# A change to a kernel

A Trainium2 kernel in raw Bass for eight cores. Each change is traced through the code before it is run; then its result is given, and at the end why.

## The inputs

From the reference program:

~~~python
D_MODEL = 4096
BATCH = 1
SEQ = 8192
DEPTH = 1
PLE_DIM = 256
HEAD_DIM = 64
ATTN_WIDTH = D_MODEL // 2
N_Q_HEADS = ATTN_WIDTH // HEAD_DIM
GQA_GROUP = 8
N_KV_HEADS = N_Q_HEADS // GQA_GROUP
KV_WIDTH = N_KV_HEADS * HEAD_DIM
WINDOW = 128
BLOCK = 128
POOL_WINDOWS = (2, 4, 8, 16)
N_POOL_GROUPS = 4
POOL_WIDTH = D_MODEL // 2
POOL_GROUP_DIM = POOL_WIDTH // N_POOL_GROUPS
IN_WIDTH = ATTN_WIDTH + 2 * KV_WIDTH + POOL_WIDTH + 2 * D_MODEL
D_FF = 11008
CONV_WIDTH = 3
RMS_EPS = 1e-6
MASK_VALUE = -1e30
kernel_name = "hybrid_swa_sink_pool_convffn_ple"
def setup_inputs(seed: int = 0) -> dict:
    key = jax.random.key(seed)
    ks = jax.random.split(key, 24)
    f32 = jnp.float32
    def w(k, shape, fan_in):
        return jax.random.normal(k, shape, f32) * (fan_in ** -0.5)
    def gain(k, n):
        return 1.0 + 0.05 * jax.random.normal(k, (DEPTH, n), f32)
    return {
        "x": jax.random.normal(ks[0], (BATCH, SEQ, D_MODEL), f32),
        "p": jax.random.normal(ks[1], (DEPTH, BATCH, SEQ, PLE_DIM), f32),
        "norm_mix_pre": gain(ks[2], D_MODEL),
        "w_in": w(ks[3], (DEPTH, D_MODEL, IN_WIDTH), D_MODEL),
        "attn_sinks": jax.random.normal(ks[4], (DEPTH, N_Q_HEADS), f32),
        "w_pool": w(ks[5], (DEPTH, N_POOL_GROUPS, POOL_GROUP_DIM, POOL_GROUP_DIM), POOL_GROUP_DIM),
        "pool_scale": 1.0 + 0.1 * jax.random.normal(ks[6], (DEPTH, POOL_WIDTH), f32),
        "w_branch_attn": w(ks[7], (DEPTH, ATTN_WIDTH, D_MODEL), ATTN_WIDTH),
        "w_branch_pool": w(ks[8], (DEPTH, POOL_WIDTH, D_MODEL), POOL_WIDTH),
        "w_out": w(ks[9], (DEPTH, D_MODEL, D_MODEL), D_MODEL),
        "norm_mix_post": gain(ks[10], D_MODEL),
        "norm_ffn_pre": gain(ks[11], D_MODEL),
        "w_up": w(ks[12], (DEPTH, D_MODEL, 2 * D_FF), D_MODEL),
        "conv_w": w(ks[13], (DEPTH, CONV_WIDTH, 2 * D_FF), CONV_WIDTH),
        "conv_b": 0.01 * jax.random.normal(ks[14], (DEPTH, 2 * D_FF), f32),
        "w_down": w(ks[15], (DEPTH, D_FF, D_MODEL), D_FF),
        "norm_ffn_post": gain(ks[16], D_MODEL),
        "norm_ple_gate": gain(ks[17], D_MODEL),
        "w_ple_gate": w(ks[18], (DEPTH, D_MODEL, D_MODEL), D_MODEL),
        "w_ple": w(ks[19], (DEPTH, PLE_DIM, D_MODEL), PLE_DIM),
        "norm_ple_post": gain(ks[20], D_MODEL),
    }
~~~

## The kernel

This version passes the check below. Parts that the changes do not touch are left out, as marked.

~~~python
import numpy as np
from contextlib import ExitStack
import concourse.bass as bass
import concourse.mybir as mybir
from concourse.bass_utils import run_bass_kernel_spmd
F32 = mybir.dt.float32
BF16 = mybir.dt.bfloat16
AF = mybir.ActivationFunctionType
ALU = mybir.AluOpType
D = 4096
NCH = 32
DFF = 11008
NFF = 86
TOK = 1024
NE = 1026
# ... lines 16 to 19 left out
EO = HALO - 2
# ... lines 21 to 26 left out
EPS = 1e-6
# ... lines 28 to 36 stand in the diff
def kf(ks, f):
# ... lines 38 to 44 left out
def plans():
# ... lines 46 to 59 left out
    dn = [[(k, 2 * g + j) for k in do for j in (0, 1)] for g in range(16)]
# ... lines 61 to 67 left out
def nblocks(name):
    return BLOCKS.get(name, 8)
def slab_table():
    seq, at, pos = [], {}, {}
# ... lines 72 to 74 left out
        pos[name] = p0 + n
# ... lines 76 to 110 left out
def GATE_ORDER(f):
    return ("ga", "ya", "gp", "yp") if f > 0 else ("ga", "gp", "ya", "yp")
def bank_table():
# ... lines 114 to 138 left out
    for j in range(NFF):
        put(("up", j, 0))
        put(("up", j, 1))
    out["total"] = tuple(n)
    return out
SLABS, AT = slab_table()
GRP = bank_table()
def end_of(key):
    n = {"k": 4, "u": 4, "pw": 2, "q": 4, "ga": 4, "gp": 4, "ya": 2, "yp": 2, "pg": 4, "pl": 1, "dn": 22, "up": 8,
         "o": 4}[key[0]]
    if key in (("o", 0), ("o", 1)):
        return AT[("o", 0)] + 8
# ... lines 151 to 180 stand in the diff
    if stage == "q" and f >= 1:
        return [5 * (f - 1) + j for j in slot_of(i)]
    if stage == "ga" and f == 0:
        return [75 + j for j in slot_of(i)] + ([80] if i == 3 else [])
    return []
def down_slab(g, pos):
    return AT[("dn", g)] + pos // 4
def build_nc():
    nc = bass.Bass("TRN2", target_bir_lowering=False)
    P = plans()
    uo, do = up_order(), down_order()
    def din(name, shape, dt=F32):
        return nc.dram_tensor(name, list(shape), dt, kind="ExternalInput").ap()
    def dscr(name, shape, dt=F32):
        return nc.dram_tensor(name, list(shape), dt, kind="Internal").ap()
    xT = din("xT", [NCH, 128, NH])
    pT_in = din("pT", [2, 128, TOK])
    wd = {n: din(n, [len(b) // nblocks(n), 128, 128 * nblocks(n)]) for n, b in P.items()}
    wv_d = din("wv", [8, 128, 1024])
# ... lines 200 to 207 left out
    out_d = nc.dram_tensor("out", [NCH, 128, TOK], F32, kind="ExternalOutput").ap()
# ... lines 209 to 213 left out
    a_d = dscr("a_scr", [NFF, 128, TOK], BF16)
    st = ExitStack()
    with st:
        def sb(name, shape, dt):
            return st.enter_context(nc.sbuf_tensor("sb_" + name, list(shape), dt))
        def sem(name):
            return st.enter_context(nc.semaphore("s_" + name))
# ... lines 221 to 227 stand in the diff
        pscale = sb("pscale", [128, 16], F32)
        esink = sb("esink", [128, 16], F32)
        invc = sb("invc", [128, 4, 18], F32)
        mask = sb("mask", [128, 2, 512], BF16)
        maskt = sb("maskt", [128, 4], BF16)
        ones_b = sb("ones_b", [128, 128], BF16)
        ones_f = sb("ones_f", [128, 128], F32)
        ones64 = sb("ones64", [128, 64], BF16)
        epst = sb("epst", [128, 1], F32)
        rstd_b = sb("rstd_b", [128, NH], F32)
# ... lines 238 to 249 left out
        SL = NE * 4
# ... lines 251 to 253 left out
        O_PO = O_AT + 16 * SZ_E
# ... lines 255 to 264 left out
        SGA = [av(O_SG, NE, F32), av(O_T, NE, F32)]
        SGP = [av(O_SG + 4104, NE, F32), av(O_T + 4104, NE, F32)]
# ... lines 267 to 269 left out
        wvt = avs(O_PO, 8, 1024, BF16)
# ... lines 271 to 274 left out
        O_S = NCH * SZ_E
        r1s = avs(O_S, 2, NE, F32)
        sqc = avs(O_S + 2 * SL, 2, NE, F32)
        accs = av(O_S + 4 * SL, NE, F32)
# ... lines 279 to 282 left out
        O_AH = NRES * 2048
        ah = avs(0, NRES, TOK, BF16)
# ... lines 285 to 290 left out
        sqe = avs(O_AH + 24576, 2, TOK, F32)
        acce = av(O_AH + 32768, TOK, F32)
        h2 = avs(0, NCH, TOK, BF16)
        O_F = 65536
# ... lines 295 to 299 left out
        sqf = avs(O_F + 13 * 4096, 2, TOK, F32)
        accf = av(O_F + 15 * 4096, TOK, F32)
# ... lines 302 to 308 stand in the diff
        s_kdup = sems("kd_dup", 4)
        s_mst = sems("mst_out", 2)
        s_land = sems("chunk_in", 32)
        s_xr = sems("xr_in", 10)
        s_rr = sems("rr_in", 9)
        s_xst = sems("x_out", 10)
        s_rst = sems("r_out", 2)
        s_ao = sems("a_out", 2)
        s_ring = sems("ring_in", 8)
        s_pe = sem("slab_used")
        s_pesq = sem("squares_summed")
        s_pev = sem("v_summed")
# ... lines 321 to 327 stand in the diff
        s_v = sem("v_act")
        s_exp = sem("exp_act")
        s_den = sem("den_act")
        s_sig = sem("sigmoid_act")
        s_rcopy = sem("r_copy_act")
# ... lines 333 to 339 stand in the diff
        s_kd = sem("kd_dve")
        s_mx = sem("mx_dve")
        s_msk = sem("mask_dve")
        s_at = sem("at_dve")
        s_mgd = sem("merged_dve")
        s_x = sem("x_dve")
        s_conv_done = sem("conv_dve")
# ... lines 347 to 362 stand in the diff
        def bank3(key):
# ... lines 364 to 382 left out
        def pair_done(e, key):
            q, n = PAIR[key]
            e.wait_ge(s_pair[q], n)
        stream = [(g, k) for g in range(16) for k in range(NRES, NFF)]
        a_stored = {}
        for n, i in enumerate(j for j in uo if not NDIR <= j < NRES):
# ... lines 389 to 392 left out
        def up_index(i):
# ... lines 394 to 400 stand in the diff
                if n > 1:
# ... lines 402 to 408 left out
            def chunk(s0, ns, b0, npc, pw, rhs, before=None):
                for i in range(ns):
# ... lines 411 to 419 left out
                    mm.then_inc(s_pe, 1)
# ... lines 421 to 449 left out
            def values(n):
# ... lines 451 to 459 left out
                if n == 4:
                    t.wait_ge(s_free[1], GRP[("pw", 15)][1])
# ... lines 462 to 478 left out
            for i in range(4):
# ... lines 480 to 491 left out
                mm.then_inc(s_pe, 1)
# ... lines 493 to 499 stand in the diff
                    t.wait_ge(s_kd, 2)
                co = 256 * (i % 2)
                m = 128 if i < 9 else 2
                for k in range(NCH):
                    mm = t.matmul(out=ps[0:m, b, co:co + 256], lhsT=h0[k][:, T0 + 128 * i:T0 + 128 * i + m],
                                  rhs=wvt[k // 4][:, (k % 4) * 256:(k % 4 + 1) * 256], start=(k == 0),
# ... lines 506 to 508 left out
            def pool_maps(gi):
                t.wait_ge(s_mx, 4 * gi + 4)
# ... lines 511 to 513 left out
                for j in range(4):
# ... lines 515 to 524 left out
                    if j % 2:
                        mm.then_inc(s_pe, 1)
# ... lines 527 to 566 left out
            for i in range(8):
                w = slab(AT[("o", 0)] + i)
                for q in range(8):
                    k, f = 4 * i + q // 2, q % 2
                    if f == 0:
                        if k < 30:
                            t.wait_ge(s_land[k], 16)
# ... lines 574 to 578 left out
                mm.then_inc(s_pe, 1)
# ... lines 580 to 583 left out
            t.wait_ge(s_acc, 31)
# ... lines 585 to 593 left out
            for i in range(8):
                w = slab(AT[("up", 0)] + i)
                for q in range(8):
# ... lines 597 to 602 left out
                    if q == 7:
                        mm.then_inc(s_pe, 1)
# ... lines 605 to 616 left out
            for g in range(16):
# ... lines 618 to 621 left out
                for pos, k in enumerate(do):
                    if pos % 4 == 0:
                        w = slab(down_slab(g, pos))
# ... lines 625 to 628 left out
                    else:
                        a = ah[k]
                        if g == 0:
                            if k < NDIR:
                                t.wait_ge(s_land[k % 32], 16 * down_land(k))
                            else:
                                t.wait_ge(s_prod, up_index(k) + 1)
                    for j in range(2):
                        if pos == 0:
                            bd[j] = take_pair(("d", 2 * g + j))
                        q = 2 * (pos % 4) + j
                        for h in range(2):
                            mm = t.matmul(out=ps[:, bd[j] + h, :], lhsT=w[:, q * 128:(q + 1) * 128],
                                          rhs=a[:, h * 512:(h + 1) * 512], start=(pos == 0), stop=(pos == NFF - 1))
                    if pos % 4 == 3 or pos == NFF - 1:
                        mm.then_inc(s_pe, 1)
            t.wait_ge(s_acc, 62)
            pair_done(t, ("d", 28))
# ... lines 647 to 653 left out
            for i in range(12):
                w = slab(AT[("pg", 0)] + i)
                for q in range(8):
# ... lines 657 to 662 left out
                    if q == 7:
                        mm.then_inc(s_pe, 1)
                    if f == 2:
# ... lines 666 to 668 left out
                                          start=(k == 0), stop=(k == 31))
# ... lines 670 to 676 stand in the diff
                for k in range(2):
                    q = 2 * f + k
                    for h in range(2):
                        mm = t.matmul(out=ps[:, b0 + h, :], lhsT=w[:, q * 128:(q + 1) * 128],
                                      rhs=pTt[k][:, h * 512:(h + 1) * 512], start=(k == 0), stop=(k == 1))
                mm.then_inc(s_pe if f == 2 else s_pepl, 1)
            for f in range(3, 32):
                b0 = take_pair(("g", f))
                run(chunk(AT[("pg", f)], 4, b0, 2, 512, lambda k, h: h2[k][:, h * 512:(h + 1) * 512]))
                b0 = take_pair(("p", f))
                run(chunk(AT[("pl", f)], 1, b0, 2, 512, lambda k, h: pTt[k][:, h * 512:(h + 1) * 512]))
            t.wait_ge(s_acc, 93)
            pair_done(t, ("p", 31))
            pair_done(t, ("g", 31))
            pair_done(t, ("p", 30))
            pair_done(t, ("g", 30))
            for h in range(2):
# ... lines 694 to 725 stand in the diff
                        a.wait_ge(s_pesq, c - 1)
                    a.activation(out=sqh[c % 2], in_=xh[c % 4], func=AF.Square).then_inc(s_sq, 1)
            a.wait_ge(s_pe, 4)
            a.wait_ge(s_const, 4)
# ... lines 730 to 738 stand in the diff
                    a.wait_ge(s_pev, i // 2 + 1)
# ... lines 740 to 743 left out
                a.activation(out=vt[i][0:m, :], in_=ps[0:m, b, 256 * (i % 2):256 * (i % 2) + 256], func=AF.Copy,
                             scale=rstdT[0:m, i:i + 1]).then_inc(s_v, 1)
            def pool_maps(gi):
# ... lines 747 to 753 stand in the diff
                    if f == 0:
                        a.wait_ge(s_small, 32)
                    p = GRP[("pw", f)][0]
# ... lines 757 to 764 stand in the diff
                for n in att_slots(stage, f, i):
# ... lines 766 to 776 left out
                    if n < 80:
# ... lines 778 to 785 left out
                        else:
                            a.activation(out=s2(Ex), in_=ps[:, b0:b0 + 2, 0:4], func=AF.Exp,
# ... lines 788 to 794 stand in the diff
            nsig = [0]
# ... lines 796 to 802 stand in the diff
                    set_done(a, (s, f))
                    dst = (SGA if s == "ga" else SGP)[f % 2]
                    a.activation(out=dst, in_=dst, func=AF.Sigmoid).then_inc(s_sig, 1)
                if (s, f) == ("ga", 0):
                    attention("ga", 0, 3)
            for f in range(30):
                for s in GATE_ORDER(f):
                    gate(s, f)
            for s, f in (("ga", 30), ("gp", 30), ("ga", 31), ("gp", 31), ("ya", 30), ("yp", 30), ("ya", 31), ("yp", 31)):
                gate(s, f)
            def result(stage, f, src, copy, sq, acc, split, freed):
                if f >= 2 or stage:
                    a.wait_ge(s_rst[f % 2], 16 * (16 * stage + f // 2))
                a.activation(out=split(copy[f % 2]), in_=src, func=AF.Copy).then_inc(s_rcopy, 1)
                if f == 0:
                    a.activation(out=split(acc), in_=src, func=AF.Square).then_inc(freed, 1)
                    return
# ... lines 820 to 838 stand in the diff
                    if p >= 2:
# ... lines 840 to 843 left out
            sqrt(rstd_b[:, 1024:1026], ps[:, bank3(("up", 0, 0)), 400:402]).then_inc(s_sqrt, 1)
# ... lines 845 to 848 left out
                a.activation(out=gact[j % 2], in_=cv[0], func=AF.Gelu_apprx_tanh).then_inc(s_gelu, 1)
# ... lines 850 to 869 stand in the diff
                    p = (8 * i + q) // 3
                    a.wait_ge(s_x, 32 + p + 1)
                    a.activation(out=h2[p], in_=xr2[p % 9], func=AF.Copy, scale=gains[:, 4, p:p + 1]).then_inc(s_h, 1)
# ... lines 873 to 877 left out
            def sigmoid(f):
                pair_done(a, ("g", f))
                a.activation(out=SG[f % 3], in_=SG[f % 3], func=AF.Sigmoid).then_inc(s_sig, 1)
            def square3(f):
                pair_done(a, ("p", f))
                if f == 0:
                    a.activation(out=accf, in_=r3s[0], func=AF.Square).then_inc(s_rsq, 1)
                    return
                if f >= 3:
                    a.wait_ge(s_acc, 62 + f - 2)
# ... lines 888 to 935 stand in the diff
                                    op0=ALU.mult).then_inc(s_h0, 1)
# ... lines 937 to 939 left out
            def kd_chunk(f, b0):
                v.wait_ge(s_pe, 4 * f + 4)
                for hf in range(2):
                    j, p0 = 2 * f + hf, 64 * hf
                    v.memset(ap=kd[j][:, NH:KW], constant=0.0)
# ... lines 945 to 959 stand in the diff
                                op=ALU.mult).then_inc(s_free[GRP[("u", f)][0]], 1)
                set_done(v, ("u", f))
                cur, width, i = ut, 1, 0
                while width < POOL_WINDOWS[gi]:
                    dst = su[i % 2]
                    link(v.tensor_tensor(out=dst[:, 2 * width - 1:NU], in0=cur[:, 2 * width - 1:NU],
                                         in1=cur[:, width - 1:NU - width], op=ALU.add))
                    cur = dst
# ... lines 968 to 970 left out
                if f >= 6:
                    v.wait_ge(s_pe, AT[("pw", (f - 6) // 4)] + 2)
                link(v.scalar_tensor_tensor(out=mx[m], in0=cur[:, 18:NU], scalar=1.0 / POOL_WINDOWS[gi],
                                            in1=ut[:, 18:NU], op0=ALU.mult, op1=ALU.subtract))
                link(v.tensor_tensor(out=cur[:, 18:36], in0=cur[:, 18:36], in1=invc[:, gi, :], op=ALU.mult))
# ... lines 976 to 984 stand in the diff
                        m = n - 1
# ... lines 986 to 999 left out
                        ins.then_inc(s_msk, 1)
# ... lines 1001 to 1023 stand in the diff
                p = GRP[(s, f)][0]
                dst = (SGA if s in ("ga", "ya") else SGP)[q]
                if s[0] == "g":
                    nsig[0] += 1
                    sig_n[(s, f)] = nsig[0]
                    v.tensor_tensor(out=s3(dst), in0=psum3((s, f)), in1=s3(rstd_b[:, EO:EO + NE]),
                                    op=ALU.mult).then_inc(s_free[p], 1)
                    if (s, f) == ("ga", 0):
                        attention("ga", 0, 3)
                    return
                v.wait_ge(s_sig, sig_n[("ga" if s == "ya" else "gp", f)])
                v.tensor_tensor(out=s3(dst), in0=s3(dst), in1=psum3((s, f)), op=ALU.mult).then_inc(s_free[p], 1)
                if s == "yp":
                    set_done(v, ("ya", f))
                    set_done(v, ("yp", f))
                    if f < 30:
                        if f >= 2:
                            v.wait_ge(s_mst[q], 16 * (f // 2))
                        v.tensor_tensor(out=MST[q], in0=SGA[q], in1=SGP[q], op=ALU.add).then_inc(s_mgd, 1)
                    else:
                        v.tensor_tensor(out=merged[f], in0=SGA[q], in1=SGP[q], op=ALU.add).then_inc(s_mgd, 1)
                    v.wait_ge(s_mgd, f + 1)
            for f in range(30):
                for s in GATE_ORDER(f):
# ... lines 1048 to 1055 stand in the diff
            def residual(base, p, X, R, gi, w):
                link(v.scalar_tensor_tensor(out=R, in0=R, scalar=gains[:, gi, p:p + 1], in1=rstd_b[:, 0:w], op0=ALU.mult,
# ... lines 1058 to 1064 stand in the diff
                    residual(0, p, xr1[p % 10], rr1[p % 9], 1, NE)
# ... lines 1066 to 1068 left out
            def conv(j, val):
                i = uo[j]
                f = NFF + i if val else i
                u, d = ug[val], cv[val]
                v.wait_ge(s_pe, end_of(("up", j)) - (0 if val or j == 0 else 4))
                p = GRP[("up", j, val)][0]
                if j >= 1:
                    v.wait_ge(s_conv_done, 2 * j - 1 + val)
                v.tensor_tensor(out=s3(u), in0=psum3(("up", j, val)), in1=s3(rstd_b[:, 0:NE]),
                                op=ALU.mult).then_inc(s_free[p], 1)
# ... lines 1079 to 1085 left out
                v.scalar_tensor_tensor(out=d, in0=u[:, 0:TOK], scalar=convp[:, f, 0:1], in1=d, op0=ALU.mult,
                                       op1=ALU.add).then_inc(s_conv_done, 1)
                if val:
                    v.wait_ge(s_conv_done, 2 * j + 2)
                    v.wait_ge(s_gelu, j + 1)
                    if NDIR <= i < NRES:
                        dst = ah[i]
                    else:
# ... lines 1094 to 1096 left out
                        dst = aout[n % 2]
                    v.tensor_tensor(out=dst, in0=d, in1=gact[j % 2], op=ALU.mult).then_inc(s_prod, 1)
                    v.wait_ge(s_prod, j + 1)
            out_no = {i: n for n, i in enumerate(x for x in uo if not NDIR <= x < NRES)}
            v.wait_ge(s_conv, 16)
            conv(0, 0)
# ... lines 1103 to 1118 stand in the diff
                    p = (8 * i + q) // 3
# ... lines 1120 to 1125 left out
            def ple_gate(f):
                v.wait_ge(s_pe, end_of(("pg", f)) if f >= 3 else AT[("pg", 0)] + 12)
# ... lines 1128 to 1131 left out
            def ple_prod(f):
                if f < 2:
                    v.wait_ge(s_pepl, f + 1)
                else:
                    v.wait_ge(s_pe, AT[("pl", max(f, 3))] + 1 if f >= 3 else AT[("pl", 0)] + 1)
                v.wait_ge(s_sig, 64 + f + 1)
                if f >= 2:
                    v.wait_ge(s_rst[f % 2], 16 * (32 + f // 2))
                    v.wait_ge(s_rsq, f - 1)
                else:
                    v.wait_ge(s_rst[f % 2], 16 * 32)
                v.tensor_tensor(out=s2(r3s[f % 2]), in0=s2(SG[f % 3]), in1=psum2(("p", f)),
# ... lines 1144 to 1158 stand in the diff
            for p in range(NCH):
# ... lines 1160 to 1162 left out
        def counted(nbufs):
            n, out = {}, {}
            for ps_, nb in enumerate(nbufs):
# ... lines 1166 to 1169 left out
        XR, RR = counted((10, 9, 9)), counted((9, 8, 7))
# ... lines 1171 to 1173 left out
        def rr_wait(e, pass_no, p):
            b, n = RR[(pass_no, p)]
            e.wait_ge(s_rr[b], n)
        XS = counted((10, 9, 9))
# ... lines 1178 to 1219 stand in the diff
                    y.wait_ge(s_h0, c - 3)
                y.dma_start(out=xh[c % 4], in_=xT[c]).then_inc(s_xh[c % 4], 16)
            y.dma_start(out=gains[:].rearrange("p a b -> p (a b)"), in_=gains_d).then_inc(s_gain, 16)
# ... lines 1223 to 1229 stand in the diff
            y.wait_ge(s_rstd, 1)
# ... lines 1231 to 1243 left out
            def dup(j):
                p0 = 64 * (j % 2)
                y.wait_ge(s_kd, j + 1)
# ... lines 1247 to 1272 stand in the diff
                            y.wait_ge(s_pe, AT[("ya", 30)])
                        y.wait_ge(s_mst[c % 2], 16 * (c // 2 + 1))
                        y.dma_start(out=merged[c], in_=mg_d[c]).then_inc(s_land[c], 16)
            r_stored = counted_r()
            def load_xr(pass_no, p):
                nb, bufs = ((10, xr1), (9, xr2), (9, xr3))[pass_no]
                src = (xT, x1_d, x2_d)[pass_no][p]
                if pass_no == 0:
                    src = src[:, EO:EO + NE]
                if pass_no == 1:
                    src = src[:, 2:NE]
# ... lines 1284 to 1291 left out
                b, _ = XR[(pass_no, p)]
                y.dma_start(out=bufs[p % nb], in_=src).then_inc(s_xr[b], 16)
            def load_rr(pass_no, p):
# ... lines 1295 to 1299 left out
                src = R_d[p] if pass_no == 0 else R_d[p][:, 0:TOK]
                b, _ = RR[(pass_no, p)]
                y.dma_start(out=bufs[p % nb], in_=src).then_inc(s_rr[b], 16)
# ... lines 1303 to 1317 left out
            def store_x(pass_no, p):
                y.wait_ge(s_x, 32 * pass_no + p + 1)
                src = ((xr1, 10), (xr2, 9), (xr3, 9))[pass_no]
                dst = (x1_d, x2_d, out_d)[pass_no][p]
                b, _ = XS[(pass_no, p)]
                y.dma_start(out=dst, in_=src[0][p % src[1]]).then_inc(s_xst[b], 16)
            def after_chunk(pass_no, p):
# ... lines 1325 to 1328 left out
                if p >= 2 and p - 2 + nx < NCH:
# ... lines 1330 to 1336 stand in the diff
                    store_r(0, 1)
# ... lines 1338 to 1340 left out
                    load_xr(0, (i - 60) // 4)
# ... lines 1342 to 1348 stand in the diff
            def store_a(j):
                i = uo[j]
                if not NDIR <= i < NRES:
                    y.wait_ge(s_prod, j + 1)
                    q = nst[0] % 2
                    nst[0] += 1
# ... lines 1355 to 1362 stand in the diff
                n = ringpos[0]
# ... lines 1364 to 1369 left out
                if n >= 8:
                    g0, k0 = stream[n - 8]
                    y.wait_ge(s_pe, down_slab(g0, do.index(k0)) + 1)
# ... lines 1373 to 1380 stand in the diff
                        stored_a(y, pos)
                        y.dma_start(out=ah[pos], in_=a_d[pos]).then_inc(s_land[pos % 32], 16)
                    if g == 0 and 50 <= pos < 56:
                        if pos == 50:
                            y.wait_ge(s_prod, NFF)
                        load_stream()
                    if k >= NRES:
                        load_stream()
                    if g == 15 and k >= NRES:
                        i = (pos - NRES) // 2
                        if pos == NRES:
                            y.wait_ge(s_pe, down_slab(15, NRES - 1) + 1)
                        if i < 9 and (pos - NRES) % 2 == 0:
                            load_xr(1, i)
                        elif i < 8:
                            load_rr(1, i)
# ... lines 1397 to 1403 stand in the diff
            def tail_loads(f):
                if 20 <= f < 29:
# ... lines 1406 to 1418 stand in the diff
                after_chunk(2, p)
# ... lines 1420 to 1429 left out
        s_pepw = sem("pool_map_summed")
        s_pepl = sem("ple_summed")
# ... lines 1432 to 1460 left out
def make_in_maps(inp, cores=range(N_CORES)):
    f = lambda a: np.ascontiguousarray(np.asarray(a, dtype=np.float32))
    P = plans()
# ... lines 1464 to 1475 left out
    wpool = f(inp["w_pool"])[0]
    wpcat = np.concatenate([wpool[g] for g in range(4)], 1)
    wv = w_in[:, COL_V:COL_V + 256].reshape(8, 4, 128, 256).transpose(0, 2, 1, 3).reshape(8, 128, 1024)
    shared = dict(
# ... lines 1480 to 1483 left out
        wpool=_pack(wpcat, P["wpool"]), wout=_pack(f(inp["w_out"])[0], P["wout"]),
        wup=_pack(f(inp["w_up"])[0], P["wup"]), wdn=_pack(f(inp["w_down"])[0], P["wdn"]),
# ... lines 1486 to 1491 left out
    for c in cores:
# ... lines 1493 to 1495 left out
        pos = np.arange(c * TOK - 2, c * TOK + 16)
# ... lines 1497 to 1510 left out
~~~

## The check

Each version is built for the chip and then run in the instruction-level simulator with its race detector on. The run must end, and the outputs must be finite and agree with the reference within bounds. A version can fail by a data race, a semaphore race, a deadlock, NaN or inf, wrong values, a read of memory that it has not written, or a refusal by the build. The simulator fills memory that was never written with NaN and refuses most reads of bytes that still belong to an earlier tile.

## Change 1, to the kernel above

~~~diff
--- before.py
+++ after.py
@@ -28,9 +28,7 @@
 N_CORES = 8
 POOL_WINDOWS = (2, 4, 8, 16)
 ARENA = 172032
-N_STG = 4
-N_BF = 6
-LOOK = 4
+N_BF = 14
 NRES = 66
 NDIR = 33
 NSTREAM = NFF - NRES
@@ -151,30 +149,6 @@
     if key == ("pg", 0):
         return AT[key] + 12
     return AT[key] + n
-def cast_engine(s):
-    name = SLABS[s][0]
-    if name in ("wu", "wpool", "wup"):
-        return "act"
-    return "act" if s % 2 else "dve"
-def use_table():
-    uses = []
-    for s in range(len(SLABS)):
-        uses.append(("w", s, cast_engine(s)))
-        i = s - AT[("k", 1)] - LOOK
-        if 0 <= i < 4:
-            uses.append(("v", 2 * i, "act"))
-            uses.append(("v", 2 * i + 1, "dve"))
-        if s == AT[("pg", 0)] + LOOK:
-            uses.append(("p", 0, "act"))
-            uses.append(("p", 1, "act"))
-    n = {"act": 0, "dve": 0}
-    done, of = [], {}
-    for u, (kind, i, eng) in enumerate(uses):
-        n[eng] += 1
-        done.append((eng, n[eng]))
-        of[(kind, i)] = u
-    return uses, done, of
-USES, CAST_N, USE_OF = use_table()
 def slot_of(i):
     return (0,) if i == 0 else (1,) if i == 1 else (2,) if i == 2 else (3, 4)
 def att_slots(stage, f, i):
@@ -221,7 +195,6 @@
         def sems(name, n):
             return [sem(f"{name}{i}") for i in range(n)]
         arena = sb("arena", [128, ARENA // 2], BF16)
-        stg = [sb(f"stg{i}", [128, 1024], F32) for i in range(N_STG)]
         wbf = [sb(f"wbf{i}", [128, 1024], BF16) for i in range(N_BF)]
         gains = sb("gains", [128, 6, NCH], F32)
         convp = sb("convp", [128, 172, 4], F32)
@@ -302,7 +275,9 @@
         pTt = avs(O_F + 18 * 4096, 2, TOK, BF16)
         xr3 = avs(O_F, 9, TOK, F32)
         rr3 = avs(O_F + 19 * 4096, 7, TOK, F32)
-        s_stg = sems("stg_in", N_STG)
+        s_w = sems("slab_in", N_BF)
+        s_wv = sems("wv_in", 8)
+        s_p = sems("p_in", 2)
         s_xh = sems("xh_in", 4)
         s_gain, s_conv, s_small, s_sink, s_mask = (sem(n) for n in ("gain_in", "conv_in", "small_in", "sink_in", "mask_in"))
         s_rsrow, s_rsT = sem("rstd_row_out"), sem("rstdT_in")
@@ -321,7 +296,6 @@
         s_pes = sem("scores_summed")
         s_pepv = sem("pv_summed")
         s_penorm = sem("norm_summed")
-        s_cact = sem("cast_act")
         s_sq = sem("square_act")
         s_sqrt = sem("sqrt_act")
         s_esink = sem("esink_act")
@@ -333,7 +307,6 @@
         s_rsq = sem("r_square_act")
         s_h = sem("h_act")
         s_gelu = sem("gelu_act")
-        s_cdve = sem("cast_dve")
         s_const = sem("const_dve")
         s_h0 = sem("h0_dve")
         s_rstd = sem("rstd_dve")
@@ -347,16 +320,13 @@
         s_prod = sem("prod_dve")
         s_r3 = sem("r3_dve")
         s_chain = sem("chain_dve")
-        s_acc = sem("acc_pool")
+        s_acc = sem("acc_dve")
         s_free = sems("set_read", 2)
         s_pair = sems("pair_read", 4)
         def s3(ap):
             return ap.rearrange("p (h n) -> p h n", h=3)
         def s2(ap):
             return ap.rearrange("p (h n) -> p h n", h=2)
-        def wait_cast(e, u):
-            eng, n = CAST_N[u]
-            e.wait_ge(s_cact if eng == "act" else s_cdve, n)
         def set_done(e, key):
             p, n = GRP[key]
             e.wait_ge(s_free[p], n)
@@ -394,7 +364,7 @@
             return uo.index(i)
         def tensor(t):
             def slab(s):
-                wait_cast(t, USE_OF[("w", s)])
+                t.wait_ge(s_w[s % N_BF], 16 * (s // N_BF + 1))
                 return wbf[s % N_BF]
             def take(key):
                 p, n = GRP[key]
@@ -493,7 +463,7 @@
             t.wait_ge(s_sqrt, 1)
             run(chunk(AT[("k", 1)], 4, 0, 3, NHP, lambda k, h: h0[k][:, h * NHP:(h + 1) * NHP]))
             for q in range(8):
-                wait_cast(t, USE_OF[("v", q)])
+                t.wait_ge(s_wv[q], 16)
             for i in range(10):
                 b = (6, 6, 7, 7, 3, 3, 4, 4, 5, 5)[i]
                 if i == 4:
@@ -670,7 +640,7 @@
                         mm.then_inc(s_pesq, 1)
             t.wait_ge(s_sqrt, 5)
             for q in range(2):
-                wait_cast(t, USE_OF[("p", q)])
+                t.wait_ge(s_p[q], 16)
             w = slab(AT[("pl", 0)])
             for f in range(3):
                 b0 = take_pair(("p", f))
@@ -694,32 +664,9 @@
                 mm = t.matmul(out=ps[:, h, :], lhsT=ones_f[:], rhs=accf[:, h * 512:(h + 1) * 512], start=True, stop=True)
             mm.then_inc(s_penorm, 1)
         def scalar(a):
-            nxt = [0]
-            def cast_to(s):
-                while nxt[0] < len(USES) and (USES[nxt[0]][0] != "w" or USES[nxt[0]][1] <= s):
-                    u = nxt[0]
-                    kind, i, eng = USES[u]
-                    nxt[0] += 1
-                    if eng != "act":
-                        continue
-                    a.wait_ge(s_stg[u % N_STG], 16 * (u // N_STG + 1))
-                    if kind == "w":
-                        if i >= N_BF:
-                            a.wait_ge(s_pe, i - N_BF + 1)
-                        w = 128 * nblocks(SLABS[i][0])
-                        dst, src = wbf[i % N_BF][:, 0:w], stg[u % N_STG][:, 0:w]
-                    elif kind == "v":
-                        dst, src = wvt[i], stg[u % N_STG][:]
-                    else:
-                        a.wait_ge(s_pe, AT[("pg", 0)])
-                        dst, src = pTt[i], stg[u % N_STG][:]
-                    a.activation(out=dst, in_=src, func=AF.Copy).then_inc(s_cact, 1)
-            def step(s):
-                cast_to(s + LOOK)
             def sqrt(dst, src):
                 return a.activation(out=dst, in_=src, func=AF.Sqrt, bias=epst[:])
             for i in range(4):
-                step(i)
                 for c in range(8 * i, 8 * i + 8):
                     a.wait_ge(s_xh[c % 4], 16 * (c // 4 + 1))
                     if c >= 2:
@@ -730,9 +677,6 @@
             sqrt(s3(rstd_b[:, 0:NH]), ps[:, 0:3, 0:NHP]).then_inc(s_sqrt, 1)
             a.wait_ge(s_sink, 16)
             a.activation(out=esink[:], in_=esink[:], func=AF.Exp).then_inc(s_esink, 1)
-            for i in range(4):
-                step(4 + i)
-            step(8)
             a.wait_ge(s_rsT, 32)
             for i in range(10):
                 if i % 2 == 0:
@@ -747,7 +691,6 @@
                 for j in range(4):
                     f = 4 * gi + j
                     if j % 2 == 0:
-                        step(AT[("pw", gi)] + j // 2)
                         a.wait_ge(s_pepw, 2 * gi + j // 2 + 1)
                     else:
                         a.wait_ge(s_pe, AT[("pw", gi)] + j // 2 + 1)
@@ -757,8 +700,6 @@
                     a.activation(out=s3(po[f]), in_=psum3(("pw", f)), func=AF.Copy,
                                  scale=pscale[:, f:f + 1]).then_inc(s_free[p], 1)
             for f in range(16):
-                for i in range(4):
-                    step(AT[("u", f)] + i)
                 if f % 4 == 1 and f > 4:
                     pool_maps(f // 4 - 1)
             def attention(stage, f, i):
@@ -788,7 +729,6 @@
                                          scale=0.125).then_inc(s_exp, 1)
             for f in range(16):
                 for i in range(4):
-                    step(AT[("q", f)] + i)
                     attention("q", f, i)
                 if f == 1:
                     pool_maps(3)
@@ -796,7 +736,6 @@
             def gate(s, f):
                 n = 4 if s[0] == "g" else 2
                 for i in range(n):
-                    step(AT[(s, f)] + i)
                     if (s, f) == ("ga", 0) and i < 3:
                         attention("ga", 0, i)
                 if s[0] == "g":
@@ -820,19 +759,13 @@
                 if f >= 3:
                     a.wait_ge(s_acc, 31 * stage + f - 2)
                 a.activation(out=split(sq[f % 2]), in_=src, func=AF.Square).then_inc(freed, 1)
-            for i in range(8):
-                step(AT[("o", 0)] + i)
             for f in range(32):
-                if f >= 2:
-                    for i in range(4):
-                        step(AT[("o", f)] + i)
                 a.wait_ge(s_pe, end_of(("o", f)))
                 result(0, f, psum3(("o", f)), r1s, sqc, accs, s3, s_free[GRP[("o", f)][0]])
             a.wait_ge(s_penorm, 1)
             bn = bank3(("o", 30))
             sqrt(s3(rstd_b[:, 0:NE]), ps[:, bn:bn + 3, 0:NP]).then_inc(s_sqrt, 1)
             for i in range(8):
-                step(AT[("up", 0)] + i)
                 for p in range(4 * i, 4 * i + 4):
                     a.wait_ge(s_x, p + 1)
                     a.activation(out=h1[p], in_=xr1[p % 10], func=AF.Copy, scale=gains[:, 2, p:p + 1]).then_inc(s_h, 1)
@@ -850,20 +783,15 @@
             gelu(0)
             for j in range(1, NFF):
                 for v in range(2):
-                    for i in range(4):
-                        step(AT[("up", j)] + 4 * v + i)
                     if v == 0:
                         gelu(j)
             for g in range(16):
-                for i in range(22):
-                    step(AT[("dn", g)] + i)
                 for f in (2 * g, 2 * g + 1):
                     a.wait_ge(s_pe, end_of(("dn", g)))
                     result(1, f, psum2(("d", f)), r2s, sqe, acce, s2, s_pair[PAIR[("d", f)][0]])
             a.wait_ge(s_penorm, 2)
             sqrt(s2(rstd_b[:, 0:TOK]), ps[:, 0:2, :]).then_inc(s_sqrt, 1)
             for i in range(12):
-                step(AT[("pg", 0)] + i)
                 for q in range(8):
                     if (8 * i + q) % 3:
                         continue
@@ -888,48 +816,28 @@
                 a.activation(out=sqf[f % 2], in_=r3s[f % 2], func=AF.Square).then_inc(s_rsq, 1)
             for f in range(3):
                 sigmoid(f)
-            step(AT[("pl", 0)])
             for f in range(3):
                 square3(f)
             for f in range(3, 32):
-                for i in range(4):
-                    step(AT[("pg", f)] + i)
                 sigmoid(f)
-                step(AT[("pl", f)])
                 square3(f)
             a.wait_ge(s_penorm, 3)
             sqrt(s2(rstd_b[:, 0:TOK]), ps[:, 0:2, :]).then_inc(s_sqrt, 1)
         def vector(v):
-            nxt, nchain = [0], [0]
-            def cast_to(s):
-                while nxt[0] < len(USES) and (USES[nxt[0]][0] != "w" or USES[nxt[0]][1] <= s):
-                    u = nxt[0]
-                    kind, i, eng = USES[u]
-                    nxt[0] += 1
-                    if eng != "dve":
-                        continue
-                    v.wait_ge(s_stg[u % N_STG], 16 * (u // N_STG + 1))
-                    if kind == "w":
-                        if i >= N_BF:
-                            v.wait_ge(s_pe, i - N_BF + 1)
-                        w = 128 * nblocks(SLABS[i][0])
-                        dst, src = wbf[i % N_BF][:, 0:w], stg[u % N_STG][:, 0:w]
-                    else:
-                        dst, src = wvt[i], stg[u % N_STG][:]
-                    v.tensor_copy(out=dst, in_=src).then_inc(s_cdve, 1)
-            def step(s):
-                cast_to(s + LOOK)
+            nchain = [0]
             def link(ins):
                 nchain[0] += 1
                 ins.then_inc(s_chain, 1)
                 v.wait_ge(s_chain, nchain[0])
+            def accumulate(acc, sq, n):
+                v.tensor_tensor(out=acc, in0=acc, in1=sq, op=ALU.add).then_inc(s_acc, 1)
+                v.wait_ge(s_acc, n)
             def recip(w):
                 return v.reciprocal(out=rstd_b[:, 0:w], in_=rstd_b[:, 0:w])
             for t_, c in ((ones_b, 1.0 / D), (ones_f, 1.0 / D), (ones64, 1.0), (epst, EPS)):
                 v.memset(ap=t_[:], constant=c).then_inc(s_const, 1)
             v.wait_ge(s_gain, 16)
             for i in range(4):
-                step(i)
                 for c in range(8 * i, 8 * i + 8):
                     v.wait_ge(s_xh[c % 4], 16 * (c // 4 + 1))
                     v.tensor_scalar(out=h0[c], in0=xh[c % 4], scalar1=gains[:, 0, c:c + 1], scalar2=None,
@@ -945,15 +853,10 @@
                     v.tensor_tensor(out=s3(kd[j][p0:p0 + 64, 0:NH]), in0=ps[p0:p0 + 64, b0:b0 + 3, 0:NHP],
                                     in1=s3(rstd_b[p0:p0 + 64, 0:NH]), op=ALU.mult).then_inc(s_kd, 1)
             kd_chunk(0, 3)
-            for i in range(4):
-                step(4 + i)
             kd_chunk(1, 0)
-            step(8)
             v.memset(ap=vt[9], constant=0.0).then_inc(s_kd, 1)
             v.wait_ge(s_small, 32)
             for f in range(16):
-                for i in range(4):
-                    step(AT[("u", f)] + i)
                 gi = f // 4
                 v.wait_ge(s_pe, end_of(("u", f)))
                 v.tensor_tensor(out=s3(ut), in0=psum3(("u", f), NUP), in1=s3(rstd_b[:, UO:UO + NU]),
@@ -976,9 +879,6 @@
                 v.tensor_tensor(out=mx[m][:, 0:18], in0=cur[:, 18:36], in1=ut[:, 18:36],
                                 op=ALU.subtract).then_inc(s_mx, 1)
                 v.wait_ge(s_mx, f + 1)
-                if f % 4 == 1 and f > 4:
-                    for i in range(2):
-                        step(AT[("pw", f // 4 - 1)] + i)
             def attention(stage, f, i):
                 for n in att_slots(stage, f, i):
                     if n > 0:
@@ -1001,23 +901,18 @@
             v.wait_ge(s_mask, 48)
             for f in range(16):
                 for i in range(4):
-                    step(AT[("q", f)] + i)
                     if i < 3:
                         attention("q", f, i)
                 v.wait_ge(s_pe, end_of(("q", f)))
                 v.tensor_tensor(out=s3(at[f]), in0=psum3(("q", f)), in1=s3(rstd_b[:, EO:EO + NE]),
                                 op=ALU.mult).then_inc(s_free[0], 1)
                 attention("q", f, 3)
-                if f == 1:
-                    for i in range(2):
-                        step(AT[("pw", 3)] + i)
             nsig = [0]
             sig_n = {}
             def gate(s, f):
                 q = f % 2
                 n = 4 if s[0] == "g" else 2
                 for i in range(n):
-                    step(AT[(s, f)] + i)
                     if (s, f) == ("ga", 0) and i < 3:
                         attention("ga", 0, i)
                 v.wait_ge(s_pe, end_of((s, f)))
@@ -1048,8 +943,11 @@
                     gate(s, f)
             for s, f in (("ga", 30), ("gp", 30), ("ga", 31), ("gp", 31), ("ya", 30), ("yp", 30), ("ya", 31), ("yp", 31)):
                 gate(s, f)
-            for s in range(AT[("o", 0)], AT[("up", 0)]):
-                step(s)
+            for f in range(1, 32):
+                if f == 1:
+                    set_done(v, ("o", 0))
+                set_done(v, ("o", f))
+                accumulate(accs, sqc[f % 2], f)
             v.wait_ge(s_sqrt, 2)
             recip(NE).then_inc(s_rstd, 1)
             v.wait_ge(s_rstd, 2)
@@ -1058,7 +956,6 @@
                                             op1=ALU.mult))
                 v.tensor_tensor(out=X, in0=X, in1=R, op=ALU.add).then_inc(s_x, 1)
             for i in range(8):
-                step(AT[("up", 0)] + i)
                 for p in range(4 * i, 4 * i + 4):
                     v.wait_ge(s_rr[p % 9], 16 * (p // 9 + 1))
                     v.wait_ge(s_xr[p % 10], 16 * (p // 10 + 1))
@@ -1103,16 +1000,16 @@
             conv(0, 1)
             for j in range(1, NFF):
                 for val in range(2):
-                    for i in range(4):
-                        step(AT[("up", j)] + 4 * val + i)
                     conv(j, val)
-            for s in range(AT[("dn", 0)], AT[("pg", 0)]):
-                step(s)
+            for f in range(1, 32):
+                if f == 1:
+                    pair_done(v, ("d", 0))
+                pair_done(v, ("d", f))
+                accumulate(acce, sqe[f % 2], 31 + f)
             v.wait_ge(s_sqrt, 4)
             recip(TOK).then_inc(s_rstd, 1)
             v.wait_ge(s_rstd, 4)
             for i in range(12):
-                step(AT[("pg", 0)] + i)
                 for q in range(8):
                     if (8 * i + q) % 3:
                         continue
@@ -1144,15 +1041,18 @@
                                 op=ALU.mult).then_inc(s_pair[PAIR[("p", f)][0]], 1)
             for f in range(3):
                 ple_gate(f)
-            step(AT[("pl", 0)])
+            def ple_square(f):
+                v.wait_ge(s_rsq, f + 1)
+                accumulate(accf, sqf[f % 2], 62 + f)
             for f in range(3):
                 ple_prod(f)
+                if f == 2:
+                    ple_square(1)
             for f in range(3, 32):
-                for i in range(4):
-                    step(AT[("pg", f)] + i)
                 ple_gate(f)
-                step(AT[("pl", f)])
                 ple_prod(f)
+                ple_square(f - 1)
+            ple_square(31)
             v.wait_ge(s_sqrt, 6)
             recip(TOK).then_inc(s_rstd, 1)
             v.wait_ge(s_rstd, 6)
@@ -1178,42 +1078,23 @@
         def down_land(k):
             return (1 if k % 32 < 30 else 0) + k // 32 + 1
         def gpsimd(g):
-            def accumulate(acc, sq, done, n):
-                for f in range(1, 32):
-                    done(f)
-                    if f > 1:
-                        g.wait_ge(s_acc, n + f - 1)
-                    g.tensor_tensor(out=acc, in0=acc, in1=sq[f % 2], op=ALU.add).then_inc(s_acc, 1)
-            accumulate(accs, sqc, lambda f: out_squared(g, f), 0)
-            accumulate(acce, sqe, lambda f: down_squared(g, f), 31)
-            accumulate(accf, sqf, lambda f: g.wait_ge(s_rsq, f + 1), 62)
-        def out_squared(e, f):
-            if f == 1:
-                set_done(e, ("o", 0))
-            set_done(e, ("o", f))
-        def down_squared(e, f):
-            if f == 1:
-                pair_done(e, ("d", 0))
-            pair_done(e, ("d", f))
+            def fetch(s):
+                name, idx = SLABS[s]
+                if s >= N_BF:
+                    g.wait_ge(s_pe, s - N_BF + 1)
+                g.dma_start(out=wbf[s % N_BF][:, 0:128 * nblocks(name)], in_=wd[name][idx]).then_inc(s_w[s % N_BF], 16)
+            for s in range(8):
+                fetch(s)
+            for q in range(8):
+                g.dma_start(out=wvt[q], in_=wv_d[q]).then_inc(s_wv[q], 16)
+            for s in range(8, AT[("pg", 0)] + 4):
+                fetch(s)
+            g.wait_ge(s_pe, AT[("pg", 0)])
+            for q in range(2):
+                g.dma_start(out=pTt[q], in_=pT_in[q]).then_inc(s_p[q], 16)
+            for s in range(AT[("pg", 0)] + 4, len(SLABS)):
+                fetch(s)
         def sync(y):
-            nxt = [0]
-            def fetch_to(s):
-                while nxt[0] < len(USES) and (USES[nxt[0]][0] != "w" or USES[nxt[0]][1] <= s):
-                    u = nxt[0]
-                    kind, i, _ = USES[u]
-                    nxt[0] += 1
-                    if u >= N_STG:
-                        wait_cast(y, u - N_STG)
-                    dst = stg[u % N_STG][:]
-                    if kind == "w":
-                        name, idx = SLABS[i]
-                        src = wd[name][idx]
-                        dst = stg[u % N_STG][:, 0:128 * nblocks(name)]
-                    else:
-                        src = wv_d[i] if kind == "v" else pT_in[i]
-                    y.dma_start(out=dst, in_=src).then_inc(s_stg[u % N_STG], 16)
-            def step(s):
-                fetch_to(s + LOOK)
             def load_x(c):
                 if c >= 4:
                     y.wait_ge(s_sq, c - 3)
@@ -1223,7 +1104,6 @@
             for c in range(3):
                 load_x(c)
             for i in range(4):
-                step(i)
                 for c in range(8 * i, 8 * i + 8):
                     if c + 3 < NCH:
                         load_x(c + 3)
@@ -1247,26 +1127,13 @@
                 y.dma_start(out=kd[j][64 - p0:128 - p0, 0:NH], in_=kd[j][p0:p0 + 64, 0:NH]).then_inc(s_kdup[j], 16)
             dup(0)
             dup(1)
-            for i in range(4):
-                step(4 + i)
             dup(2)
             dup(3)
-            step(8)
             first_gate = AT[("ga", 0)]
-            for s in range(AT[("u", 0)], first_gate):
-                step(s)
-            def gates(f):
-                for s in GATE_ORDER(f):
-                    for i in range(4 if s[0] == "g" else 2):
-                        step(AT[(s, f)] + i)
             for f in range(30):
-                gates(f)
                 y.wait_ge(s_mgd, f + 1)
                 y.dma_start(out=mg_d[f], in_=MST[f % 2]).then_inc(s_mst[f % 2], 16)
-            for s in range(AT[("ga", 30)], AT[("ya", 30)]):
-                step(s)
             for i in range(8):
-                step(AT[("ya", 30)] + i)
                 for c in range(30):
                     if min(7, c // 4) == i:
                         if c == 0:
@@ -1330,7 +1197,6 @@
                     load_xr(pass_no, p - 2 + nx)
             o0 = AT[("o", 0)]
             for s in range(o0, AT[("up", 0)]):
-                step(s)
                 i = s - o0
                 if i == 7:
                     store_r(0, 0)
@@ -1342,7 +1208,6 @@
                 if i >= 62 and (i - 62) % 4 == 0 and (i - 62) // 4 < 9:
                     load_rr(0, (i - 62) // 4)
             for i in range(8):
-                step(AT[("up", 0)] + i)
                 for p in range(4 * i, 4 * i + 4):
                     after_chunk(0, p)
             nst = [0]
@@ -1355,8 +1220,6 @@
                     y.dma_start(out=a_d[i], in_=aout[q]).then_inc(s_ao[q], 16)
             store_a(0)
             for j in range(1, NFF):
-                for i in range(8):
-                    step(AT[("up", j)] + i)
                 store_a(j)
             ringpos = [0]
             def load_stream():
@@ -1373,8 +1236,6 @@
                 y.dma_start(out=ring[n % 8], in_=a_d[k]).then_inc(s_ring[n % 8], 16)
             for g in range(16):
                 for pos, k in enumerate(do):
-                    if pos % 4 == 0:
-                        step(down_slab(g, pos))
                     if g == 0 and pos < NDIR:
                         if pos == 0:
                             y.wait_ge(s_pe, AT[("dn", 0)])
@@ -1397,7 +1258,6 @@
                 store_r(1, 2 * g)
                 store_r(1, 2 * g + 1)
             for i in range(12):
-                step(AT[("pg", 0)] + i)
                 for q in range(8):
                     if (8 * i + q) % 3 == 0:
                         after_chunk(1, (8 * i + q) // 3)
@@ -1406,13 +1266,9 @@
                     load_xr(2, f - 20)
                 if 22 <= f < 29:
                     load_rr(2, f - 22)
-            step(AT[("pl", 0)])
             for f in range(3):
                 store_r(2, f)
             for f in range(3, 32):
-                for i in range(4):
-                    step(AT[("pg", f)] + i)
-                step(AT[("pl", f)])
                 store_r(2, f)
                 tail_loads(f)
             for p in range(NCH):
~~~

### Trace

1. Hunks in order.
 - Constants: `N_STG` and `LOOK` go, `N_BF` becomes 14; the cast tables go.
 - Buffers: `stg` goes and `wbf` grows.
 - Semaphores: `s_w` (14), `s_wv` (8) and `s_p` (2) replace `s_stg`, `s_cact` and `s_cdve`; `s_acc` moves to the vector engine.
 - Tensor: three cast waits become DMA waits.
 - Scalar and vector: all `step` calls go. Vector gains `accumulate` for `accs`, `acce` and `accf`.
 - Gpsimd: `accumulate` goes; `fetch`, the `wvt` loads and the `pTt` loads arrive.
 - Sync: all `step` calls go; stores and reloads remain.

2. Space. `stg` held 4 × 1024 × 4 = 16384 bytes per partition. `wbf` goes from 6 × 2048 = 12288 to 14 × 2048 = 28672, which is 16384 more. The net is zero. Semaphores rise by 24 − 6 = 18. The printed lists come to 153, and the Trainium skill gives 256 per core, of which some are reserved.

3. Operand legality. `g.dma_start(out=wbf[...], in_=wd[name][idx])` reads F32 (`din` default) and writes BF16. The Trainium skill allows a cast during DMA only on the GpSimd path, and these are all on `g`. The shapes are [128, 128·nblocks] on both sides. `wv_d[q]` is [128, 1024], matching `wvt[q]`; `pT_in[q]` is [128, 1024], matching `pTt[q]`.

4. Slab ring. Fetches 0..13 have no wait.
 - Slab 14 waits `s_pe >= 1`, so slab 0 has been read; it lands in slot 0, and tensor waits `s_w[0] >= 32`.
 - Slab 100 goes to slot 2 with a wait of 87 on `s_pe`, and the reader waits 16·8 = 128.
 - A second DMA on one slot semaphore starts only after the tensor engine has used the earlier slab, hence after its full 16. Two DMAs never share a semaphore in flight.
 - Is a slab still read after its count? `("pl", 0)` serves three f values, and `mm.then_inc(s_pe if f == 2 else s_pepl, 1)` counts it only at the last.

5. Can gpsimd stall before a needed slab? The only wait outside `fetch` is `g.wait_ge(s_pe, AT[("pg", 0)])`, placed after slabs up to pg0+3. Reaching that count needs only slabs below pg0, all issued before. The first `pg` slabs are loaded too, so tensor goes on. No cycle.

6. `wvt` loads. They are issued at the start, behind eight slab DMAs, with no wait. Formerly scalar wrote its tiles after `a.wait_ge(s_pe, 4)` and vector after `kd_chunk(0, 3)`. Question: does anything earlier occupy O_PO .. O_PO+16384? `O_PO = O_AT + 16 * SZ_E` is the later home of `po`, written only by `pool_maps` after the v matmuls. The startup tiles `xh` and `sqh` are defined in omitted lines; if one lay here, this would race. No printed line places them there, so this remains the open risk.

7. `pTt`, at O_F + 73728 = 139264 to 143360, waits only for the last `dn` slab. Scalar's final results and vector's accumulation can still run then.
 - `sqe` starts at O_AH + 24576 = 159744, and `acce` at 167936: both clear.
 - `xr2`/`rr2` together are 17 × 4096 bytes, which fit below 135168 if they start at O_F, though their lines are omitted.
 - `ring` (16384) and `r2s` (8192) exactly fill the 24576 bytes before `sqe`. If `r2s` directly precedes `sqe`, as `r1s` precedes `sqc`, pTt meets `ring`, which tensor has finished at that count. The definitions are omitted; the printed neighbours favour no conflict.

8. Accumulation, out stage. Vector's f=1 waits `set_done` for ("o",0) and ("o",1), then adds `sqc[1]` into `accs`, giving s_acc=1. Scalar f=3 waits `31*0 + 3 - 2 = 1` before rewriting `sqc[1]`. At f=31 vector reaches 31, the value tensor waits for. Each add is followed by `v.wait_ge(s_acc, n)`, which covers the read-after-write on the same engine that the skill says the DRAIN after each vector op does not protect. The down stage repeats this with `pair_done` and 31+f, ending at 62. Vector has no other work that scalar needs in either loop.

9. Accumulation, PLE: could vector and scalar lock?
 - After product 2, vector waits `s_rsq >= 2`, from scalar's `square3(1)`, which needs no s_acc. The add gives 63.
 - At f=3 vector does gate 3, product 3, then `ple_square(2)` waiting 3; `square3(2)` has no acc wait. Scalar's `square3(3)` wants 63, already reached.
 - At f=4 `ple_square(3)` waits 4, met by that square; `square3(4)` wants 64, which the previous trip gave.
 - The last call reaches 93. Each `sqf` slot is reread before its overwrite, because `square3(f)` waits 62 + f − 2. No lock.

10. Sync without pacing. What waits went with its `step`s?
 - Merged reloads over `h0` retain `y.wait_ge(s_pe, AT[("ya", 30)])`, after every gate matmul, and `s_mst` for each store.
 - `ah` reloads keep `y.wait_ge(s_pe, AT[("dn", 0)])` and `stored_a`.
 - The first ring loads keep `s_prod >= NFF`; later ones keep their `down_slab` count.
 - The g=15 prefetch keeps `down_slab(15, NRES - 1) + 1`.
 - For `load_xr(0, ...)` at i=60, the stores earlier in that same loop keep sync behind scalar's copies, though some of those lines are omitted.

11. Scalar and vector without pacing. Their incidental waits were `s_pe` counts near the current slab. The real consumers keep theirs, among them `end_of(...)` before many PSUM reads, `s_pev` for values, `s_pepw` for pool maps. `kd_chunk` keeps `v.wait_ge(s_pe, 4 * f + 4)`. `conv` keeps its `end_of`, `s_conv_done` and `s_gelu` waits. Writing `r2s` over convolution buffers follows the tensor engine's reading of all activations, whose reloads waited for their stores.

12. Weighing. The ring, the cast DMA and the moved sums all close. The riskiest new access is the unguarded `wvt` load of step 6, followed by `pTt`. For the latter, `g.wait_ge(s_pe, AT[("pg", 0)])` is the closing line under the layout inferred in step 7. No printed line yields a failure, so a pass is the likelier result; a data race over an omitted arena placement is the main alternative.

Verdict before the run: it passes the check (chance of passing: 68 in 100).

### Result

The version failed with a semaphore race.

~~~text
SemaphoreRace: PE (I-36503) waits for semaphore $141 s_chunk_in0 >= 32, which can be met by SP (I-55666) (incremented it to 32) and also by SP (I-55730) (incremented it to 48): on hardware the wait may pass after either.
~~~

## Trying a fix

The message has PE waiting for `s_chunk_in0` >= 32, which SP can meet by an increment to 32 or by one to 48. The merged reload of chunk 0 gives 16. The loop over `pos < NDIR` then issues `ah[0]` (32) and, because `pos % 32` is 0 again, `ah[32]` (48). `down_land(0)` is 2, so PE waits for 32. In the deleted `step(down_slab(g, pos))`, position 32 waited for the cast of `dn` slab 8, which with six slots waited for `dn` slabs 0 to 2 to be used. Now both loads can be in flight together. The repair must order the second load after PE's wait for the first. Waiting in sync for the slab that uses `ah[0]` supplies this. The other 31 semaphores get only one direct `ah` load each.

~~~diff
--- before.py
+++ after.py
@@ -1241,4 +1241,6 @@
                             y.wait_ge(s_pe, AT[("dn", 0)])
                         stored_a(y, pos)
+                        if pos >= 32:
+                            y.wait_ge(s_pe, down_slab(0, do.index(pos - 32)) + 1)
                         y.dma_start(out=ah[pos], in_=a_d[pos]).then_inc(s_land[pos % 32], 16)
                     if g == 0 and 50 <= pos < 56:
~~~

PE passes its wait for `ah[0]` before counting that slab, so the increment to 48 comes after the wait for 32. The new wait could lock only if that slab needed `ah[32]`. The old pacing asked for three `dn` slabs at this point and passed; where index 0 lies in the order is in left-out lines. No space or semaphore is added. What remains is a second fault in left-out lines, such as an arena overlap with the early `wvt` or `pTt` loads. Chance of passing: 77 in 100.

The patched version passed the check.

The run confirms that ordering `ah[32]` behind the slab using `ah[0]` cures the race, and shows no second fault; the patched version was not run on a chip. Where `do.index(0)` lies is in left-out lines; the run shows only that the wait did not lock. Two sentences written before the run need correction. The repair need not follow PE's wait: it would be enough for sync to wait for `s_land[0]` >= 32, the increments that PE's wait counts, before it issues `ah[32]`. The condition for a lock was also too narrow: the new wait would lock if that slab, or any slab before it, needed `ah[32]` or a ring load that sync issues only after it. The added wait also holds sync's later work. A semaphore of its own for `ah[32]` would also do.

## Why change 1 failed

The rule for a wait for at least a count of DMA increments is that an uncounted increment must be ordered after the wait, or after the increments that it counts. `stored_a` and the wait at `AT[("dn", 0)]` order neither; the deleted pacing, through the slab casts, likely did. A chip could be harmed: the Trainium skill's DMA page says that two DMAs in flight on one semaphore let a wait pass early, with stale data read.

The trace in hindsight. Step 10 went wrong. It asked what waits went with the `step`s, yet for the `ah` reloads it only noted the waits that they "keep". Those guard the buffer and the source; the target semaphore was not counted. `s_land[pos % 32]` beside `NDIR = 33` shows the one index that two loads of this loop share, and the deleted `step(down_slab(g, pos))` inside that very loop was the printed line that tied sync to the slab casts between the two loads.

Step 4 made the right test, "Two DMAs never share a semaphore in flight", but only for `s_w`. Step 12's "No printed line yields a failure" is therefore false.

Step 6's suspicion about `wvt` is no fault in the check: the patched version has the same load and shows no race there. Step 7's layout stays an inference. The arithmetic in steps 2, 4 and 7 recounts correctly.

To carry over. When a change removes slab pacing from a DMA-issuing queue, list every semaphore index that two loads on that queue share (here by a modulo smaller than the load count), and, where a consumer waits for less than the total, check that a remaining wait orders the later load either after the consumer's wait for the earlier threshold or after the increments which that wait counts.
